# A change to a kernel

A Trainium2 kernel in raw Bass. Each change is traced through the code before it is run; then its result is given, and at the end why.

## The inputs

From the reference program:

~~~python
D_MODEL = 1024
BATCH = 1
SEQ = 256
DEPTH = 2
GRID_W = 64
N_MEM = 256
HEAD_DIM = 64
N_MIX_HEADS = D_MODEL // HEAD_DIM
ML_HEADS = (3 * N_MIX_HEADS) // 8
NA_HEADS = (N_MIX_HEADS - ML_HEADS) // 2
GLA_HEADS = N_MIX_HEADS - ML_HEADS - NA_HEADS
ML_DIM = ML_HEADS * HEAD_DIM
NA_DIM = NA_HEADS * HEAD_DIM
GLA_DK = HEAD_DIM // 2
GLA_KDIM = GLA_HEADS * GLA_DK
GLA_VDIM = GLA_HEADS * HEAD_DIM
D_MIX = ML_DIM + NA_DIM + GLA_VDIM
GLA_RANK = 16
GLA_TAU = 16.0
NA_KH_MAX = 8
NA_KW = 16
ML_CHUNK = 128
GLA_CHUNK = 64
X_HEADS = 4
X_HEAD_DIM = D_MODEL // X_HEADS
D_FF = ((8 * D_MODEL // 3 + 127) // 128) * 128
EPS = 1e-6
IN_SIZES = (ML_DIM, ML_DIM, ML_DIM, ML_DIM, 4 * ML_HEADS,
            NA_DIM, NA_DIM, NA_DIM,
            GLA_KDIM, GLA_KDIM, GLA_VDIM, GLA_VDIM, 2 * GLA_RANK)
IN_COLS = sum(IN_SIZES)
kernel_name = 'hybrid_mlstm_natten_gla_encoder'
~~~

The reference program's inputs, by name, type and shape:

~~~text
x: float32 [1, 256, 1024]
mem: float32 [1, 256, 1024]
mix_norm_g: float32 [2, 1024]
w_in: float32 [2, 1024, 3512]
ml_conv_w: float32 [2, 3, 768]
ml_conv_b: float32 [2, 768]
ml_gate_b: float32 [2, 4, 6]
ml_norm_g: float32 [2, 384]
na_rpb: float32 [2, 5, 15, 31]
gla_a_w2: float32 [2, 2, 16, 160]
gla_a_b: float32 [2, 2, 160]
gla_norm_g: float32 [2, 320]
w_out: float32 [2, 1024, 1024]
xattn_norm_g: float32 [2, 1024]
mem_norm_g: float32 [2, 1024]
w_xq: float32 [2, 1024, 1024]
w_xk: float32 [2, 1024, 1024]
w_xv: float32 [2, 1024, 1024]
w_xo: float32 [2, 1024, 1024]
ffn_norm_g: float32 [2, 1024]
w_up: float32 [2, 1024, 5632]
ffn_conv_w: float32 [2, 3, 2816]
ffn_conv_b: float32 [2, 2816]
w_down: float32 [2, 2816, 1024]
final_norm_g: float32 [1024]
~~~

## The kernel

This version passes the check below. Parts that the changes do not touch are left out, as marked.

~~~python
from contextlib import ExitStack
import concourse.bass as bass
from concourse import mybir
F32 = mybir.dt.float32
F32R = mybir.dt.float32r
ALU = mybir.AluOpType
ACT = mybir.ActivationFunctionType
AX = mybir.AxisListType
P = 128
DM, T, DEPTH = 1024, 256, 2
GW, DH = 64, 64
MLH, NAH, GLH = 6, 5, 5
ML, NA, GK, GV = MLH * DH, NAH * DH, GLH * 32, GLH * DH
TT, KT = T // P, DM // P
# ... lines 15 to 86 left out
def layer_events(l):
    j = []
    def job(name, bank, unit=None, at=l):
        j.append(((at, name), bank, unit and (at, unit)))
    def used(unit):
        j.append((None, None, (l, unit)))
    def tm(name, banks):
        used(name + "a")
# ... lines 95 to 106 stand in the diff
    job("gp", 1)
    job("z0", 2)
    job("z1", 3)
# ... lines 110 to 184 left out
    NA_FILL[_l] = ((), (4,), (5,), (6,), (7,), (), ())
XATTN = (("xs", 0), ("xs", 1), ("xs", 2), ("xt", 0), ("xs", 3), ("xt", 1), ("xo_", 0), ("xt", 2), ("xo_", 1),
         ("xt", 3), ("xo_", 2), ("xo_", 3))
# ... lines 188 to 194 stand in the diff
    if l == 0:
        s += [f"mt_{i}" for i in range(4)]
    s += ["v0", "v1"]
# ... lines 198 to 234 left out
for _e, _names in zip("AD", ([x for l in range(DEPTH) for x in layer_drains(l)[i]] for i in range(2))):
# ... lines 236 to 247 left out
R_MIX, R_XN, R_MN, R_FN, R_MG = 0, 8, 16, 24, 32
R_CW, R_CB, R_GB = 40, 58, 64
RA = 68
RB_W, RB_B, RB = 0, 66, 88
ARENA = 8192
KEEP = 4096
def build(nc, a, out):
    with ExitStack() as ctx:
        def sb(name, shape, dt=F32):
            return ctx.enter_context(nc.sbuf_tensor(name, shape, dt))
        def sem(name):
            return ctx.enter_context(nc.semaphore(name))
# ... lines 260 to 263 left out
        tmb = sb("tmb", [P, TT, DM])
# ... lines 265 to 269 left out
        rt = sb("rt", [P, TT])
        ident = sb("ident", [P, P])
# ... lines 272 to 281 left out
        rowa = sb("rowa", [RA, P])
        rowb = sb("rowb", [RB, P])
        pcols = sb("pcols", [P, DEPTH, RA + RB])
# ... lines 285 to 294 left out
        with ExitStack() as mixer:
# ... lines 296 to 299 left out
            gg = mixer.enter_context(nc.sbuf_tensor("gg", [P, TT, GV], F32))
# ... lines 301 to 342 left out
        b1 = carve(4, T, at=0)
        b2 = carve(4, T)
        b3 = carve(4, T)
# ... lines 346 to 348 left out
        at = carve(GLH, 2, TT, LG)
# ... lines 350 to 356 left out
        zc = tmb[:, 1, :].rearrange("p (a b) -> p a b", b=T)
        xp = tmb[:].rearrange("p t (x n) -> p (t x) n", n=T).rearrange("p (h t) n -> p h t n", t=TT)
        mtm = xk[:].rearrange("p a b -> p (a b)").rearrange("p (t c) -> p t c", t=TT)
        gfin = memT[:].rearrange("p a b -> p (a b)")[:, 0:DM]
        mlh = qk[:, 0:3, :].rearrange("p a b -> p (a b)").rearrange("p (t h d) -> p t h d", t=TT, d=DH)
        sq = qk[:, 3:6, :].rearrange("p a b -> p (a b)").rearrange("p (t h d) -> p t h d", t=TT, d=DH)
        glh = bt[:, 0:2].rearrange("p a b c -> p (a b c)")[:, 0:640].rearrange("p (t h d) -> p t h d", t=TT, d=DH)
# ... lines 364 to 378 left out
        te_done = sem("te_done")
        drained = {"A": sem("drained_act"), "D": sem("drained_dve")}
# ... lines 381 to 386 stand in the diff
        rstd_ready = sem("rstd_ready")
        xn_ready = sem("xn_ready")
        memn_ready = sem("memn_ready")
        mixed_ready = sem("mixed_ready")
# ... lines 391 to 393 left out
        gfin_in = sem("gfin_in")
# ... lines 395 to 408 left out
        bc_ready = sem("bc_ready")
        eb_ready = sem("eb_ready")
# ... lines 411 to 416 left out
        fconv_ready = sem("fconv_ready")
        gelu_ready = sem("gelu_ready")
# ... lines 419 to 425 stand in the diff
                (rowa, R_MN, 8, P, lambda l: a["mem_norm_g"][l:l + 1, :].rearrange("o (r c) -> (o r) c", c=P)),
                (rowa, R_FN, 8, P, lambda l: a["ffn_norm_g"][l:l + 1, :].rearrange("o (r c) -> (o r) c", c=P)),
                (rowa, R_MG, 3, P, lambda l: a["ml_norm_g"][l:l + 1, :].rearrange("o (r c) -> (o r) c", c=P)),
# ... lines 429 to 437 left out
        NPRM = len(prow)
        def is_filled(eng, l, name):
            eng.wait_ge(te_done, DONE[l, name])
        def is_used(eng, l, unit):
            eng.wait_ge(te_done, USED[l, unit])
        def is_drained(eng, l, name):
            e, i = DRAIN[l, name]
            eng.wait_ge(drained[e], i)
        def hi_is(eng, l, group, k):
            eng.wait_ge(xhi_ready, KT * GROUPS.index((l, group)) + k + 1)
        def lo_is(eng, l, group, k):
            eng.wait_ge(xlo_ready, KT * GROUPS.index((l, group)) + k + 1)
# ... lines 450 to 453 left out
        def mixed_parts(k):
            lo, hi = k * P, k * P + P
            return [(slice(max(lo, a) - lo, min(hi, b) - lo), v)
                    for a, b, v in ((0, ML, forwards), (ML, ML + NA, backwards), (ML + NA, DM, forwards)) if max(lo, a) < min(hi, b)]
# ... lines 458 to 464 stand in the diff
            for t in range(TT):
                sp.dma_start(h[:, t, :], a["x"][t * P:(t + 1) * P, :]).then_inc(tok_in[t], 16)
            def load(gu):
                if gu >= RING:
                    sp.wait_ge(lo_done, gu - RING + 1)
                (l, _), m, k0, nk, cols = UNITS[gu]
                dst = raw[:, gu % RING, 0:SIZE[gu]].rearrange("p (k n) -> p k n", k=nk)
                src = a[m][l, k0 * P:(k0 + nk) * P, :]
                o = 0
                for c, n in cols:
                    sp.dma_start(dst[:, :, o:o + n], src[:, c:c + n].rearrange("(k p) n -> p k n", p=P)).then_inc(landed[gu % RING], 16)
# ... lines 476 to 482 left out
            for gu in range(U):
                l, name = UNITS[gu][0]
                if name == "mix" and l == 0:
                    sp.wait_ge(const_ready, 1)
                    load_parameters(sp, 0, slice(5, NPRM))
                if name == "nqk4" and l == 0:
                    sp.wait_ge(const_ready, 3)
                    load_gates(0)
                    for t in range(TT):
                        sp.dma_start(mtm[:, t, :], a["mem"][t * P:(t + 1) * P, :]).then_inc(mem_in, 16)
                if name == "nq":
                    if l:
                        sp.wait_ge(mixed_ready, l)
                    for half in range(2):
                        for hh in range(NAH):
                            off = (hh * 15 + 5 - half) * 31 - 48
                            v = a["na_rpb"][l:l + 1]
                            src = bass.AP(v.tensor, v.offset + off, [[1, GW], [31, 6], [1, GW]])
                            sp.dma_start(bt[64 * half:64 * half + 64, hh], src).then_inc(bt_in, 16)
# ... lines 502 to 504 left out
                if name == "gva" and l + 1 < DEPTH:
                    is_filled(sp, l, "z1")
                    is_drained(sp, l, "mix")
                    load_gates(l + 1)
                load(gu)
# ... lines 510 to 518 stand in the diff
        def _(pool):
            g = nc.gpsimd
            n = [0]
# ... lines 522 to 529 left out
            pool.sem_inc(const_ready, 1)
            step(g.memset(ident[:], 0.0))
            sel(ident[:], ALU.not_equal, 1.0, 0, [[-1, P]], 1)
# ... lines 533 to 538 stand in the diff
            for d in range(2):
                for kind in range(2):
                    sel(perm[:, kind, 32 * d:32 * d + MLH], ALU.not_equal, 1.0, -(12 * d + 6 * kind), [[-1, MLH]], 1)
            pool.sem_inc(const_ready, 1)
# ... lines 543 to 548 left out
                sel(win[q, 0:48], ALU.is_ge, NEG, -63 + 8, [[1, 48]], 1)
                sel(win[q, 16:64], ALU.is_ge, NEG, 63 + 7 - 16, [[-1, 48]], -1)
            sel(bdm[:], ALU.is_ge, 0.0, 0, [[-32, 4], [0, DH]], 1)
# ... lines 552 to 557 stand in the diff
            pe.wait_ge(const_ready, 2)
            turns = [0]
            for l in range(DEPTH):
                def bank(name, *shape):
                    return bank_of(l, name, *shape)
                def free(name, at=l):
                    prev = before(at, name)
                    if prev:
                        is_drained(pe, *prev)
# ... lines 567 to 575 left out
                def fm_blocks(name, group, blocks, fresh=False, at=l):
# ... lines 577 to 589 left out
                    if blocks[-1][2] == KT and blocks[-1][0] == WCOLS[UNIT[u]] // P - 1:
                        last.then_inc(te_done, 1)
                def fm_alternating(name, group, fresh):
# ... lines 593 to 603 left out
                    last.then_inc(te_done, 1)
                def fm_unit(name, group, fresh=False):
                    fm_blocks(name, group, [(f, 0, KT) for f in range(WCOLS[UNIT[l, name]] // P)], fresh)
                def tm_half(unit, half, names, n, group, fresh=False, tokens=(0, 1), ks=range(4)):
# ... lines 608 to 610 left out
                    for t in tokens:
# ... lines 612 to 620 left out
                        if (half == "b" or t == TT - 1) and k == 3:
                            last.then_inc(te_done, 1)
                def tm_alternating(unit, names, n, group, fresh):
# ... lines 624 to 634 left out
                    last.then_inc(te_done, 1)
# ... lines 636 to 643 left out
                def turn_tokens(group, t):
                    turns[0] += 1
                    pe.wait_ge(xn_ready, turns[0])
                    for i in range(4):
                        for k in (i, i + 4):
                            last = nc.tensor.transpose(turned_bank(l, group, k)[:, t * P:(t + 1) * P], tmb[:, t, k * P:(k + 1) * P], ident[:])
# ... lines 650 to 656 stand in the diff
                if l:
                    fm_blocks("xk1", "prev_nmem", [(0, 0, KT)])
                for i in range(4):
# ... lines 660 to 672 stand in the diff
                pe.wait_ge(const_ready, 5)
                free("gp")
                is_drained(pe, l, "mix")
                mm(bank("gp")[0:64, 0:T], perm[:, 0, :], gsb[:, :], start=True, stop=True)
                mm(bank("gp")[0:64, T:2 * T], perm[:, 1, :], gsb[:, :], start=True, stop=True).then_inc(te_done, 1)
                pe.wait_ge(gate_in, 16 * 3 * (l + 1))
                for z in range(2):
# ... lines 680 to 682 left out
                    last.then_inc(te_done, 1)
                fm_unit("qk1", "n1")
                fm_unit("qk2", "n1")
                if l == 0:
                    pe.wait_ge(memn_ready, TT)
                    for i in range(4):
# ... lines 689 to 694 left out
                        last.then_inc(te_done, 1)
# ... lines 696 to 701 left out
                last.then_inc(te_done, 1)
                for hh in range(MLH + 1):
                    if hh < MLH:
# ... lines 705 to 709 left out
                        last.then_inc(te_done, 1)
                    if hh:
                        g = hh - 1
                        is_drained(pe, l, f"mls{g}")
# ... lines 714 to 720 left out
                        last.then_inc(te_done, 1)
# ... lines 722 to 918 left out
        def _(act):
            A = nc.scalar.activation
            nlink = [0]
            def link(ins):
                nlink[0] += 1
                ins.then_inc(act_chain, 1)
                act.wait_ge(act_chain, nlink[0])
            def drain(ins):
                ins.then_inc(drained["A"], 1)
            def table(f):
                A(spare[:, :], eps[:, :], f)
            def square(t, n, junk=tmb):
# ... lines 931 to 934 left out
                else:
                    A(rt[:, t:t + 1], ss[:, t, 1:2], ACT.Sqrt, scale=1.0 / DM, bias=ss[:, t, 0:1]).then_inc(rstd_ready, 1)
            def square_all(src, t):
                link(A(tmb[:, t, :], src[:, t, :], ACT.Square, accum_out=ss[:, t, 0:1]))
                A(rt[:, t:t + 1], ss[:, t, 0:1], ACT.Sqrt, scale=1.0 / DM, bias=eps[:, :]).then_inc(rstd_ready, 1)
            nhi = [0]
            def hi_upto(l, unit):
                while nhi[0] <= UNIT[l, unit]:
# ... lines 943 to 946 left out
                    A(whi[:, gu % RING, 0:SIZE[gu]], raw[:, gu % RING, 0:SIZE[gu]], ACT.Copy).then_inc(hi_done, 1)
# ... lines 948 to 954 left out
            for l in range(DEPTH):
                pcol = pcols[:, l, :]
                def bank(name, *shape):
                    return bank_of(l, name, *shape)
                def split_hi(unit):
                    hi_upto(l, unit)
# ... lines 961 to 967 left out
                def memory_hi(group, at, ks):
                    for k in ks:
                        A(PAIR[group][0][:, k, :], memT[:, k, :], ACT.Copy, scale=pcols[:, at, R_MN + k:R_MN + k + 1]).then_inc(xhi_ready, 1)
                def take_xk(at, j):
                    is_filled(act, at, f"xk{j}")
                    drain(A(xk[:, 2 * j:2 * j + 2, :], bank_of(at, f"xk{j}", 2, T), ACT.Copy))
                def take(nm):
# ... lines 975 to 977 left out
                    if nm == "gk":
                        drain(A(gk[:, 0, :], b2T[:, 0, :], ACT.Copy))
                    elif nm == "nq":
                        A(backwards(naq[:, 0, :]), forwards(b2T[:, 0, :]), ACT.Copy, scale=DH ** -0.5)
                        drain(A(backwards(naq[:, 1, :]), forwards(b2T[:, 1, :]), ACT.Copy, scale=DH ** -0.5))
                    elif nm == "nk":
                        drain(A(nak[:, 0:2, :], b2T, ACT.Copy))
                    elif nm[0] == "o":
                        drain(A(eo[:, int(nm[-1]), :], b[:, 0:ML], ACT.Tanh, scale=0.5))
                    elif nm[:2] == "gg":
                        t = int(nm[-1])
                        A(gg[:, t, :], b[:, 0:GV], ACT.Copy)
                        drain(A(eg[:, t, :], b[:, 0:GV], ACT.Tanh, scale=0.5))
                    else:
# ... lines 992 to 998 stand in the diff
                        square(t, n)
                    split_hi("mix")
                    is_drained(act, l - 1, "fd_3")
# ... lines 1002 to 1008 left out
                drain(A(gq[:, 0, :], bank("gq", 2, T)[:, 0, :], ACT.Copy, scale=32 ** -0.5))
# ... lines 1010 to 1014 left out
                def conv(i):
                    is_filled(act, l, f"qk{i}")
                    for f in range(2):
                        j = 2 * i + f
                        last = A(qk[:, j, :], bank(f"qk{i}", 2, T)[:, f, :], ACT.Identity,
                                 scale=pcol[:, R_CW + 6 + j:R_CW + 7 + j], bias=pcol[:, R_CB + j:R_CB + j + 1])
                    last.then_inc(conv_ready, 1)
# ... lines 1022 to 1027 stand in the diff
                drain(A(gk[0:32, 1, :], b[64:96, 0:T], ACT.Copy))
                split_hi("qk1")
                conv(0)
# ... lines 1031 to 1033 left out
                drain(A(nak[0:64, 2, :], b[64:128, 0:T], ACT.Copy))
                act.wait_ge(const_ready, 5)
                for z in range(2):
# ... lines 1037 to 1040 left out
                    drain(last)
                split_hi("va")
                act.wait_ge(gates_ready, l + 1)
# ... lines 1044 to 1062 stand in the diff
                split_hi("nk")
                is_drained(act, l, "gt")
                for d in range(2):
# ... lines 1066 to 1068 left out
                for hh in range(MLH + 1):
                    if hh < MLH:
                        is_drained(act, l, f"mlb{hh}")
                        A(E[:, hh % 2, :], E[:, hh % 2, :], ACT.Exp).then_inc(e_ready, 1)
                    if hh:
                        g = hh - 1
                        is_filled(act, l, f"mlo{g}")
                        drain(A(hraw[:, :, :, g, :], bank(f"mlo{g}")[:, 0:260].rearrange("p (t d e) -> p t d e", t=TT, d=2), ACT.Copy))
                    if hh < MLH:
                        for i, nm in enumerate(ML_FILL[hh]):
                            if i < len(ahead[hh]):
                                split_hi(ahead[hh][i])
                            take(nm)
                for hh in range(NAH + 2):
# ... lines 1083 to 1088 stand in the diff
                            for t in range(TT):
                                last = A(np_[:, n % 2, t, :], np_[:, n % 2, t, :], ACT.Exp, scale=-1.0,
                                         bias=nmax[:, 2 * n + t:2 * n + t + 1], accum_out=nsum[:, 2 * n + t:2 * n + t + 1])
                            last.then_inc(np_ready, 1)
                    if hh == 0:
                        split_hi("xk2" if l else "xk0")
                        is_used(act, l, "gga")
                        memory_hi("mem", l, range(4))
                        take("gg0")
# ... lines 1098 to 1107 stand in the diff
                            take_xk(l, i // 2)
                def head_root(v, i):
                    act.wait_ge(hsum_ready, 2 * l + i)
                    A(v, v, ACT.Sqrt, scale=1.0 / DH, bias=eps[:, :]).then_inc(hroot_ready, 1)
# ... lines 1112 to 1115 left out
                drain(A(xv[:, 0, 0:512], bank("xv0_0"), ACT.Copy))
                for i in range(4):
                    is_filled(act, l, f"go{i}")
                    q = slice(64 * (i % 2), 64 * (i % 2) + 64)
                    drain(A(glh[q, i // 2].rearrange("p h d -> p (h d)"), bank(f"go{i}")[q, 0:GV], ACT.Copy))
                split_hi("wo0a")
                is_filled(act, l, "xv0_1")
                drain(A(xv[:, 1, 0:512], bank("xv0_1"), ACT.Copy))
# ... lines 1124 to 1133 left out
                for t in range(TT):
                    is_drained(act, l, f"wo0{t}")
# ... lines 1136 to 1138 left out
                for t in range(TT):
                    is_drained(act, l, f"wo1{t}")
                    square(t, 1)
                is_filled(act, l, "xv1_0")
                drain(A(xv[:, 0, 512:1024], bank("xv1_0"), ACT.Copy))
                turned("n2", R_XN)
                is_filled(act, l, "xv1_1")
                drain(A(xv[:, 1, 512:1024], bank("xv1_1"), ACT.Copy))
# ... lines 1147 to 1149 left out
                for i in range(4):
# ... lines 1151 to 1154 left out
                    drain(A(xq[:, 2 * i:2 * i + 2, :], bank(f"xq{i}", 2, T), ACT.Copy, scale=XD ** -0.5))
                def soft(hh):
# ... lines 1157 to 1160 left out
                    drain(last)
                def turned_soft(hh):
                    is_filled(act, l, f"xt{hh}")
                    drain(A(xpt[:, hh].rearrange("p a b -> p (a b)"), bank(f"xt{hh}"), ACT.Copy))
                def head_hi(hh):
                    is_filled(act, l, f"xo_{hh}")
                    A(xhi[:, 2 * hh:2 * hh + 2, :], bank(f"xo_{hh}", 2, T), ACT.Copy).then_inc(xhi_ready, 2)
# ... lines 1168 to 1181 left out
                for t in range(TT):
                    is_drained(act, l, f"xw0{t}")
# ... lines 1184 to 1187 left out
                for t in range(TT):
                    is_drained(act, l, f"xw1{t}")
# ... lines 1190 to 1193 left out
                for p in range(NP):
# ... lines 1195 to 1199 left out
                    for f in range(2):
                        j = 2 * p + f
                        last = A(fy[:, p % 2, f, :], bank(f"fa{p}", 2, T)[:, f, :], ACT.Identity,
                                 scale=pcol[:, RA + RB_W + 22 + j:RA + RB_W + 23 + j], bias=pcol[:, RA + RB_B + j:RA + RB_B + j + 1])
                    last.then_inc(fconv_ready, 1)
                    split_hi((f"fa{p + 1}" if p else "fg1") if p + 1 < NP else f"fd{p}")
                    is_drained(act, l, f"fa{p}")
                    A(fy[:, p % 2], fy[:, p % 2], ACT.Gelu_apprx_tanh).then_inc(gelu_ready, 1)
                    is_drained(act, l, f"fg{p}")
                    A(fhi[:, p % 2], fu[:, p % 2], ACT.Copy).then_inc(fhi_ready, 1)
                table(ACT.Sqrt)
                if l + 1 < DEPTH:
                    hi_upto(l + 1, "xk1")
            for t in range(TT):
# ... lines 1214 to 1224 stand in the diff
            ts, tt, stt = V.tensor_scalar, V.tensor_tensor, V.scalar_tensor_tensor
            dve.wait_ge(const_ready, 2)
            for half in range(2):
# ... lines 1228 to 1230 left out
            def link(ins):
                nlink[0] += 1
                ins.then_inc(dve_chain, 1)
                dve.wait_ge(dve_chain, nlink[0])
            def drain(ins):
                ins.then_inc(drained["D"], 1)
            nroot = [0]
            def root_ready(t):
                nroot[0] += 1
                dve.wait_ge(rstd_ready, nroot[0])
            def inverse_root(t):
                root_ready(t)
                link(V.reciprocal(rt[:, t:t + 1], rt[:, t:t + 1]))
            def normed(t):
                inverse_root(t)
                ts(tmb[:, t, :], h[:, t, :], rt[:, t:t + 1], None, ALU.mult).then_inc(xn_ready, 1)
            nlo = [0]
            def lo_upto(l, unit):
                while nlo[0] <= UNIT[l, unit]:
# ... lines 1250 to 1252 left out
                    tt(wlo[:, gu % RING, 0:n_], raw[:, gu % RING, 0:n_], whi[:, gu % RING, 0:n_], ALU.subtract).then_inc(lo_done, 1)
                    nlo[0] += 1
            for l in range(DEPTH):
                pcol = pcols[:, l, :]
                def bank(name, *shape):
                    return bank_of(l, name, *shape)
                def split_lo(unit):
                    lo_upto(l, unit)
# ... lines 1261 to 1267 left out
                def memory_lo(group, at, ks):
                    hi, lo = PAIR[group]
                    for k in ks:
                        hi_is(dve, l, group, k)
                        stt(lo[:, k, :], memT[:, k, :], pcols[:, at, R_MN + k:R_MN + k + 1], hi[:, k, :], ALU.mult, ALU.subtract
# ... lines 1273 to 1279 stand in the diff
                    hh = h[:, t, n * 512:(n + 1) * 512]
                    drain(tt(hh, hh, bank(f"{name}{n}{t}"), ALU.add))
                if l == 0:
# ... lines 1283 to 1291 stand in the diff
                    for t in range(TT):
                        inverse_root(t)
                        ts(mtm[:, t, :], mtm[:, t, :], rt[:, t:t + 1], None, ALU.mult).then_inc(memn_ready, 1)
                split_lo("qk1")
                def conv(i):
                    dve.wait_ge(conv_ready, 3 * l + i + 1)
                    y = qk[:, 2 * i:2 * i + 2, :]
                    b = bank(f"qk{i}", 2, T)
                    for f in range(2):
                        j = 2 * i + f
                        ins = stt(y[:, f, 1:T], b[:, f, 0:T - 1], pcol[:, R_CW + j:R_CW + j + 1], y[:, f, 1:T], ALU.mult, ALU.add)
                    link(ins)
                    for f in range(2):
                        j = 2 * i + f
                        ins = stt(y[:, f, 0:T - 1], b[:, f, 1:T], pcol[:, R_CW + 12 + j:R_CW + 13 + j], y[:, f, 0:T - 1], ALU.mult, ALU.add)
                    drain(ins)
# ... lines 1308 to 1310 left out
                V.tensor_copy(gI[:, :], bank("gp")[0:64, 0:T])
                drain(V.tensor_copy(gF[:, :], bank("gp")[0:64, T:2 * T]))
                is_drained(dve, l, "gp")
# ... lines 1314 to 1319 stand in the diff
                V.tensor_tensor_scan(gB[0:32, :], ones[0:32, :], gF[0:32, :], 0.0, ALU.mult, ALU.add)
                link(V.tensor_tensor_scan(gB[32:64, ::-1], ones[32:64, :], gF[32:64, ::-1], 0.0, ALU.mult, ALU.add))
                link(tt(gI[:, :], gI[:, :], gB[:, :], ALU.subtract))
                V.tensor_tensor_scan(gA[0:32, :], gI[0:32, :], gI[0:32, :], 0.0, ALU.max, ALU.max)
                link(V.tensor_tensor_scan(gA[32:64, ::-1], gI[32:64, ::-1], gI[32:64, ::-1], 0.0, ALU.max, ALU.max))
                link(tt(gB[:, :], gB[:, :], gA[:, :], ALU.add))
# ... lines 1326 to 1332 stand in the diff
                    y = qk[:, 2 * i:2 * i + 2, :]
                    stt(y, qe[:, 2 * i:2 * i + 2, :], 1.0, y, ALU.add, ALU.mult).then_inc(qk_ready, 1)
                split_lo("nq")
                is_filled(dve, l, "gt")
                drain(V.tensor_copy(gt[:].rearrange("p t k c -> p (t k) c"), bank("gt", 4, P)[:, :, 0:64]))
                is_drained(dve, l, "gt")
                ahead = ("nk", "gk", "nvb", "gva", "oa", "gga")
                between = {4: "gvb", 5: "ob"}
                for hh in range(MLH):
# ... lines 1342 to 1349 left out
                    drain(stt(e[:, 512:768], nb[:, 1, :], aj(1, 1), mlm[:, 1, :], ALU.add, ALU.min))
# ... lines 1351 to 1359 left out
                    drain(stt(w[:, 512:768], s[:, 1, :], sc, e[:, 512:768], ALU.mult, ALU.mult))
# ... lines 1361 to 1364 left out
                    if hh == 1:
# ... lines 1366 to 1368 left out
                        V.tensor_tensor_scan(bc[:, 1023:511:-1], reset[:], la[:, 1023:511:-1], 0.0, ALU.mult, ALU.add).then_inc(bc_ready, 1)
                    if hh == 2:
                        dve.wait_ge(bt_in, 16 * 2 * NAH * (l + 1))
                        bv = bt[:].rearrange("p a b c -> p (a b) c")
                        tt(bv, bv, win[:].rearrange("p (o c) -> p o c", o=1).broadcast_to([P, 6 * NAH, GW]), ALU.min).then_inc(bias_ready, 1)
                def head_squares(v, squares, n, nh):
                    link(tt(squares, v, v, ALU.mult))
                    V.reduce_sum(hs[:, n:n + 2 * nh].rearrange("p (t h) -> p t h", t=TT), squares, AX.X).then_inc(hsum_ready, 1)
                def scaled(v, n, c, width, gate, i, gain):
                    dve.wait_ge(hroot_ready, 2 * l + i)
                    nh = width // DH
                    s = hs[:, n:n + 2 * nh]
                    link(V.reciprocal(s, s))
                    link(ts(s, s, 0.5, None, ALU.mult))
                    s = s.rearrange("p (t h o) -> p t h o", t=TT, o=1)
                    for t in range(TT):
                        ins = tt(v[:, t], v[:, t], s[:, t].broadcast_to([P, nh, DH]), ALU.mult)
                    link(ins)
                    return stt(tmb[:, :, c:c + width], gate[:], gain, v.rearrange("p t h d -> p t (h d)"), ALU.add, ALU.mult)
                for hh in range(NAH + 2):
                    if hh >= 2:
                        g = hh - 2
                        dve.wait_ge(np_ready, NAH * l + g + 1)
                        link(V.reciprocal(nsum[:, 2 * g:2 * g + 2], nsum[:, 2 * g:2 * g + 2]))
                        is_filled(dve, l, f"nao{g}")
# ... lines 1394 to 1396 left out
                        drain(last)
                    if hh < NAH and hh % 2 == 0:
                        if hh == 0:
                            dve.wait_ge(bias_ready, l + 1)
                        for n in range(hh, min(hh + 2, NAH)):
# ... lines 1402 to 1406 left out
                            drain(last)
                    if hh == 0:
                        split_lo("ggb")
                        is_drained(dve, l, f"mlo{MLH - 1}")
# ... lines 1411 to 1413 left out
                        link(tt(den[:, :], den[:, :], em[:].rearrange("p t d h -> p (t d h)"), ALU.max))
                        link(V.reciprocal(den[:, :], den[:, :]))
                        split_lo("xk2" if l else "xk0")
# ... lines 1417 to 1424 stand in the diff
                        for d in range(2):
# ... lines 1426 to 1433 stand in the diff
                            e = cv(b1)[:, :, (LG - 1) * (1 - d):(LG - 1) * (1 - d) + 1]
                            last = tt(cv(b4), cv(b3), e.broadcast_to([P, 2 * NCH, LG]), ALU.mult)
# ... lines 1436 to 1441 left out
                drain(V.tensor_copy(ktx[:].rearrange("p a b c -> p (a b c)"), bank("kt0")))
                is_filled(dve, l, "kt1")
                drain(V.tensor_copy(kty[:].rearrange("p a b c -> p (a b) c"), bank("kt1", 4, P)[:, :, 0:32]))
                if l + 1 < DEPTH:
                    parameters("next_par", l + 1)
                for i in range(4):
# ... lines 1448 to 1451 left out
                    drain(last)
# ... lines 1453 to 1465 left out
                dve.sem_inc(drained["D"], 4)
# ... lines 1467 to 1476 left out
                split_lo("xv1a")
                scaled(mlh, 0, 0, ML, eo, 1, 1.0)
# ... lines 1479 to 1487 stand in the diff
                        last = stt(forwards(ylo[r, k, :]), v(turned_bank(l, "mx", k)[r, :]), pcol[r, R_MG + k:R_MG + k + 1],
                                   forwards(yhi[r, k, :]), ALU.mult, ALU.subtract)
# ... lines 1490 to 1505 left out
                def most(hh):
                    is_filled(dve, l, f"xs{hh}")
                    V.tensor_reduce(nmax[:, 2 * hh:2 * hh + 2], bank(f"xs{hh}", TT, T), AX.X, ALU.max, negate=True).then_inc(xmax_ready, 1)
                def shares(g):
                    is_drained(dve, l, f"xs{g}")
# ... lines 1511 to 1514 left out
                def head_lo(hh):
                    hi_is(dve, l, "xo", 2 * hh + 1)
                    tt(xlo[:, 2 * hh:2 * hh + 2, :], bank(f"xo_{hh}", 2, T), xhi[:, 2 * hh:2 * hh + 2, :], ALU.subtract).then_inc(xlo_ready, 2)
# ... lines 1518 to 1538 left out
                for p in range(NP):
# ... lines 1540 to 1551 left out
                    drain(ins)
                    split_lo((f"fa{p + 1}" if p else "fg1") if p + 1 < NP else f"fd{p}")
                    dve.wait_ge(gelu_ready, NP * l + p + 1)
                    is_filled(dve, l, f"fg{p}")
                    drain(tt(fu[:, p % 2], bank(f"fg{p}", 2, T), y, ALU.mult))
                    dve.wait_ge(fhi_ready, NP * l + p + 1)
# ... lines 1558 to 1587 stand in the diff
def kernel(**inputs):
    import concourse.bacc as bacc
    import numpy as np
# ... lines 1591 to 1603 left out
~~~

## The check

Each version is built for the chip and then run in the instruction-level simulator with its race detector on. The run must end, and the outputs must be finite and agree with the reference within bounds. A version can fail by a data race, a semaphore race, a deadlock, NaN or inf, wrong values, a read of memory that it has not written, or a refusal by the build. The simulator fills memory that was never written with NaN and refuses most reads of bytes that still belong to an earlier tile.

## Change 1, to the kernel above

~~~diff
--- before.py
+++ after.py
@@ -95,12 +95,14 @@
         job(name + "0", banks[0])
         job(name + "1", banks[1], name + "b")
     if l == 0:
-        job("par", 7)
+        job("mixrow", 0)
     for i in range(4):
         job(f"n1_{i}", 2 + i)
     if l:
         job("xk1", 0, "xk1")
     job("gq", 1, "gq")
+    if l == 0:
+        job("par", 0)
     job("mix", 6, "mix")
     job("qk0", 7, "qk0")
     job("nqk4", 0, "nqk4")
@@ -188,7 +190,7 @@
 def layer_drains(l):
     s, v = [], []
     if l == 0:
-        v.append("par")
+        v += ["mixrow", "par"]
     s += ["xk1"] if l else []
     s += ["gq", "mix", "nqk4", "z0", "z1"]
     v += ["qk0", "gp", "qk1", "qk2", "gt"]
@@ -381,6 +383,7 @@
         const_ready = sem("const_ready")
         tok_in = [sem(f"tok_in{t}") for t in range(TT)]
         mem_in = sem("mem_in")
+        mixrow_in = sem("mixrow_in")
         prm_in = sem("prm_in")
         gate_in = sem("gate_in")
         bt_in = sem("bt_in")
@@ -419,7 +422,9 @@
         fhi_ready = sem("fhi_ready")
         flo_ready = sem("flo_ready")
         gained_ready = sem("gained_ready")
-        fin_ready = [sem(f"fin_ready{t}") for t in range(TT)]
+        inv_ready = sem("inv_ready")
+        fin_ready = sem("fin_ready")
+        last_ready = sem("last_ready")
         stored = sem("stored")
         prow = [(rowa, R_MIX, 8, P, lambda l: a["mix_norm_g"][l:l + 1, :].rearrange("o (r c) -> (o r) c", c=P)),
                 (rowa, R_XN, 8, P, lambda l: a["xattn_norm_g"][l:l + 1, :].rearrange("o (r c) -> (o r) c", c=P)),
@@ -458,7 +463,7 @@
         def load_parameters(eng, l, rows=slice(None)):
             for tile, r, n, c, src in prow[rows]:
                 at = slice(*c) if isinstance(c, tuple) else slice(0, c)
-                eng.dma_start(tile[r:r + n, at], src(l)).then_inc(prm_in, 16)
+                eng.dma_start(tile[r:r + n, at], src(l)).then_inc(mixrow_in if l == 0 and r == R_MIX and tile is rowa else prm_in, 16)
         block = ctx.enter_context(nc.Block())
         @block.sync
         def _(sp):
@@ -510,9 +515,9 @@
             lo_is(sp, DEPTH - 1, "mem", KT - 1)
             hi_is(sp, DEPTH - 1, "mem", KT - 1)
             sp.dma_start(gfin, bass.AP(a["final_norm_g"].tensor, 0, [[0, P], [1, DM]])).then_inc(gfin_in, 16)
-            for t, n in ((0, 0), (1, 0), (1, 1)):
+            for i, (t, n) in enumerate(((0, 0), (0, 1), (1, 0))):
                 c = slice(512 * n, 512 * n + 512)
-                sp.wait_ge(fin_ready[t], n + 1)
+                sp.wait_ge(fin_ready, i + 1)
                 sp.dma_start(out[t * P:(t + 1) * P, c], tmb[:, t, c]).then_inc(stored, 16)
             sp.wait_ge(stored, 16 * 2 * TT)
         @block.gpsimd
@@ -533,6 +538,7 @@
             pool.sem_inc(const_ready, 1)
             step(g.memset(w2[:], 0.0))
             pool.sem_inc(const_ready, 1)
+            pool.wait_ge(xn_ready, TT)
             for v, x in ((gq, 0.0), (gk, 0.0), (perm, 0.0), (mlm, 0.0), (glm, 1.0), (bdm, 1.0), (win, 3e38),
                          (ones, 1.0), (reset, 1.0), (mv, 1.0)):
                 step(g.memset(v[:], x))
@@ -552,6 +558,11 @@
             sel(bdm[:], ALU.is_ge, 0.0, 31, [[32, 4], [0, DH]], -1)
             step(g.memset(reset[:].rearrange("p (c n) -> p c n", n=LG)[:, :, 0:1], 0.0))
             pool.sem_inc(const_ready, 1)
+            pool.wait_ge(gfin_in, 16)
+            for i in (0, 2, 1, 3):
+                t, c = i % 2, slice(512 * (i // 2), 512 * (i // 2) + 512)
+                is_drained(pool, DEPTH - 1, f"fd_{i}")
+                g.tensor_tensor(tmb[:, t, c], h[:, t, c], gfin[:, c], ALU.mult).then_inc(gained_ready, 1)
         @block.tensor
         def _(pe):
             mm = nc.tensor.matmul
@@ -650,7 +661,7 @@
                         if t == TT - 1:
                             last.then_inc(te_done, 1)
                 def parameters(name, at):
-                    pe.wait_ge(prm_in, 16 * NPRM * (at + 1))
+                    pe.wait_ge(prm_in, 16 * (NPRM * (at + 1) - 1))
                     free(name)
                     nc.tensor.transpose(bank(name)[:, 0:RA], rowa[:, :], ident[0:RA, 0:RA])
                     nc.tensor.transpose(bank(name)[:, P:P + RB], rowb[:, :], ident[0:RB, 0:RB]).then_inc(te_done, 1)
@@ -660,13 +671,16 @@
                     free(f"n1_{i}")
                 turn_tokens("n1", 0)
                 if l == 0:
-                    parameters("par", 0)
+                    pe.wait_ge(mixrow_in, 16)
+                    nc.tensor.transpose(bank("mixrow")[:, 0:8], rowa[0:8, :], ident[0:8, 0:8]).then_inc(te_done, 1)
                 else:
                     fm_blocks("xk1", "prev_nmem", [(1, 0, 4)])
                 turn_tokens("n1", 1)
                 if l:
                     fm_blocks("xk1", "prev_nmem", [(1, 4, KT)])
                 fm_unit("gq", "n1", True)
+                if l == 0:
+                    parameters("par", 0)
                 fm_unit("mix", "n1")
                 fm_unit("qk0", "n1")
                 fm_unit("nqk4", "n1")
@@ -992,7 +1006,7 @@
                         drain(A((nav if nm[:2] == "nv" else gv)[:, int(nm[-1]), :], b[:, 0:GV], ACT.Copy))
                 split_hi("gq")
                 if l == 0:
-                    is_drained(act, l, "par")
+                    is_drained(act, l, "mixrow")
                 else:
                     for t, n in ((0, 0), (0, 1), (1, 0)):
                         is_drained(act, l - 1, f"fd_{2 * n + t}")
@@ -1022,6 +1036,8 @@
                 act.wait_ge(gate_in, 16 * 3 * (l + 1))
                 is_filled(act, l, "mix")
                 b = bank("mix")
+                if l == 0:
+                    is_drained(act, l, "par")
                 A(gsb[:, :], b[0:24, 0:T], ACT.Identity, bias=gbias[:, :])
                 A(gaT[96:128, :], b[96:128, 0:T], ACT.Copy)
                 A(gq[0:32, 1, :], b[32:64, 0:T], ACT.Copy, scale=32 ** -0.5)
@@ -1044,19 +1060,20 @@
                 A(gE[:, :], gE[:, :], ACT.Exp)
                 act.wait_ge(zb_ready, l + 1)
                 link(A(zb, zb, ACT.Exp))
+                conv(1)
                 split_hi("vb")
                 A(gE[:, :], gE[:, :], ACT.Ln, bias=ones[0:64, 0:1]).then_inc(gln_ready, 1)
                 A(zb, zb, ACT.Ln, bias=ones[:, 0:1]).then_inc(zl_ready, 1)
-                conv(1)
                 conv(2)
                 if l == 0:
                     for i in range(4):
                         is_filled(act, l, f"mt_{i}")
                         drain(A(memT[:, 2 * i:2 * i + 2, :], bank(f"mt_{i}", 2, T), ACT.Copy))
                 for i in range(3):
+                    if i == 1:
+                        split_hi("nq")
                     is_drained(act, l, f"qk{i}")
                     A(qe[:, 2 * i:2 * i + 2, :], qk[:, 2 * i:2 * i + 2, :], ACT.Tanh, scale=0.5).then_inc(tanh_ready, 1)
-                split_hi("nq")
                 for t in range(TT):
                     is_filled(act, l, f"v{t}")
                     drain(A(mv[:, t, :, 0:DH], bank(f"v{t}")[:, 0:ML].rearrange("p (h d) -> p h d", d=DH), ACT.Copy))
@@ -1083,6 +1100,14 @@
                     if 1 <= hh <= NAH:
                         is_filled(act, l, f"nat{hh - 1}")
                         drain(A(npt[:, (hh - 1) % 2].rearrange("p a b c -> p (a b c)"), bank(f"nat{hh - 1}"), ACT.Copy))
+                    if hh == 1:
+                        if l == 0:
+                            split_hi("xk1")
+                        act.wait_ge(bc_ready, l + 1)
+                        A(b1[:], zc, ACT.Exp, scale=1.0 / 16).then_inc(eb_ready, 1)
+                        A(b3[:], zc, ACT.Exp, scale=-1.0 / 16).then_inc(eb_ready, 1)
+                    if hh == 2 and l:
+                        split_hi("xk3")
                     if hh < NAH and hh % 2 == 0:
                         for n in range(hh, min(hh + 2, NAH)):
                             is_drained(act, l, f"nas{n}")
@@ -1098,10 +1123,6 @@
                         is_used(act, l, "ggb")
                         memory_hi("mem", l, range(4, KT))
                         take("gg1")
-                        act.wait_ge(bc_ready, l + 1)
-                        A(b1[:], zc, ACT.Exp, scale=1.0 / 16).then_inc(eb_ready, 1)
-                        A(b3[:], zc, ACT.Exp, scale=-1.0 / 16).then_inc(eb_ready, 1)
-                        split_hi("xk3" if l else "xk1")
                     for i in NA_FILL[l][hh]:
                         if i % 2:
                             split_hi({1: "xk2", 3: "xk3", 5: "xv0a", 7: "xv0b"}[i])
@@ -1214,11 +1235,11 @@
                 for n in range(2):
                     is_drained(act, DEPTH - 1, f"fd_{2 * n + t}")
                     square(t, n, xv)
-                act.wait_ge(gained_ready, 2)
-                c = slice(512 * t, 512 * t + 512)
-                A(tmb[:, 0, c], tmb[:, 0, c], ACT.Copy, scale=rt[:, 0:1]).then_inc(fin_ready[0], 1)
-            act.wait_ge(fin_ready[0], 2)
-            act.dma_start(out[0:P, 512:1024], tmb[:, 0, 512:1024]).then_inc(stored, 16)
+            act.wait_ge(inv_ready, 1)
+            act.wait_ge(gained_ready, 2 * TT)
+            A(tmb[:, 1, 512:1024], tmb[:, 1, 512:1024], ACT.Copy, scale=rt[:, 1:2]).then_inc(last_ready, 1)
+            act.wait_ge(last_ready, 1)
+            act.dma_start(out[P:2 * P, 512:1024], tmb[:, 1, 512:1024]).then_inc(stored, 16)
         @block.vector
         def _(dve):
             V = nc.vector
@@ -1273,7 +1294,8 @@
                             ).then_inc(xlo_ready, 1)
                 def parameters(name, at):
                     is_filled(dve, l, name)
-                    V.tensor_copy(pcols[:, at, 0:RA], bank(name)[:, 0:RA])
+                    first = 0 if at else 8
+                    V.tensor_copy(pcols[:, at, first:RA], bank(name)[:, first:RA])
                     drain(V.tensor_copy(pcols[:, at, RA:RA + RB], bank(name)[:, P:P + RB]))
                 def added(name, n, t):
                     is_filled(dve, l, f"{name}{n}{t}")
@@ -1283,9 +1305,12 @@
                     for t in range(TT):
                         dve.wait_ge(tok_in[t], 16)
                         normed(t)
-                    parameters("par", 0)
+                    is_filled(dve, l, "mixrow")
+                    drain(V.tensor_copy(pcols[:, 0, 0:8], bank("mixrow")[:, 0:8]))
                     split_lo("gq")
                 turned("n1", R_MIX)
+                if l == 0:
+                    parameters("par", 0)
                 split_lo("nqk4")
                 if l == 0:
                     dve.wait_ge(mem_in, 16 * TT)
@@ -1314,6 +1339,8 @@
                 stt(gE[:, :], gF[:, :], -1.0, gF[:, :], ALU.mult, ALU.min).then_inc(gates_ready, 1)
                 is_drained(dve, l, "z1")
                 stt(zb, zs[:], -1.0, zs[:], ALU.mult, ALU.min).then_inc(zb_ready, 1)
+                split_lo("va")
+                conv(1)
                 split_lo("vb")
                 dve.wait_ge(gln_ready, l + 1)
                 link(stt(gF[:, :], gF[:, :], 0.0, gE[:, :], ALU.min, ALU.subtract))
@@ -1326,7 +1353,6 @@
                 link(ts(gA[:, :], gA[:, :], -1.0, None, ALU.mult))
                 link(V.tensor_copy(gsplit[0:64, :], gA[:, :]))
                 tt(gsplit[64:128, :], gA[:, :], gsplit[0:64, :], ALU.subtract).then_inc(scan_ready, 1)
-                conv(1)
                 conv(2)
                 for i in range(3):
                     dve.wait_ge(tanh_ready, 3 * l + i + 1)
@@ -1417,8 +1443,8 @@
                         memory_lo("mem", l, range(KT))
                         link(tt(hr[:, :, 0:DH], hr[:, :, 0:DH], den[:].rearrange("p (n o) -> p n o", o=1).broadcast_to([P, 24, DH]), ALU.mult))
                         link(tt(mlh, hraw[:, :, 0, :, 0:DH], hraw[:, :, 1, :, 0:DH], ALU.add))
-                    if hh == 1:
-                        split_lo("xk3" if l else "xk1")
+                    if hh == 1 and l == 0:
+                        split_lo("xk1")
                     if hh == 2:
                         dve.wait_ge(eb_ready, 2 * l + 2)
                         is_drained(dve, l, "gk")
@@ -1426,8 +1452,7 @@
                             tt(b2[:, 2 * d:2 * d + 2, :], gq[:], b1[:, 2 * d:2 * d + 2, :], ALU.mult)
                             ins = tt(b3[:, 2 * d:2 * d + 2, :], gk[:], b3[:, 2 * d:2 * d + 2, :], ALU.mult)
                         link(ins)
-                        if l == 0:
-                            split_lo("xk2")
+                        split_lo("xk3" if l else "xk2")
                     if hh == 3:
                         for d in range(2):
                             cv = lambda v: v[:, 2 * d:2 * d + 2, :].rearrange("p a (c n) -> p (a c) n", n=LG)
@@ -1479,9 +1504,8 @@
                 link(stt(gg[:], eg[:], 1.0, gg[:], ALU.add, ALU.mult))
                 is_drained(dve, l, "go3")
                 head_squares(glh, glq, 12, GLH)
+                scaled(glh, 12, ML + NA, GV, gg, 2, 0.0).then_inc(mixed_ready, 1)
                 split_lo("wo0a")
-                scaled(glh, 12, ML + NA, GV, gg, 2, 0.0).then_inc(mixed_ready, 1)
-                split_lo("wo0b")
                 for k in range(KT):
                     hi_is(dve, l, "mx", k)
                     for r, v in mixed_parts(k):
@@ -1558,30 +1582,28 @@
                     tt(flo[:, p % 2], fu[:, p % 2], fhi[:, p % 2], ALU.subtract).then_inc(flo_ready, 1)
                 if l + 1 < DEPTH:
                     lo_upto(l + 1, "gq")
-                def with_gain(t):
-                    return tt(tmb[:, t, :], h[:, t, :], gfin, ALU.mult)
+                def finished(t, n):
+                    c = slice(512 * n, 512 * n + 512)
+                    dve.wait_ge(gained_ready, TT * t + n + 1)
+                    ts(tmb[:, t, c], tmb[:, t, c], rt[:, t:t + 1], None, ALU.mult).then_inc(fin_ready, 1)
                 for i in (0, 2, 1, 3):
                     n, t = i // 2, i % 2
+                    if i == 3 and l + 1 == DEPTH:
+                        inverse_root(0)
+                        finished(0, 0)
                     is_filled(dve, l, f"fd_{i}")
                     hh = h[:, t, n * 512:(n + 1) * 512]
                     drain(tt(hh, hh, bank(f"fd_{i}"), ALU.add))
-                    if i == 2 and l + 1 == DEPTH:
-                        dve.wait_ge(gfin_in, 16)
-                        is_drained(dve, l, "fd_2")
-                        with_gain(0).then_inc(gained_ready, 1)
-                        root_ready(0)
-                        V.reciprocal(rt[:, 0:1], rt[:, 0:1]).then_inc(gained_ready, 1)
                 if l + 1 < DEPTH:
                     normed(0)
                     lo_upto(l + 1, "mix")
                     normed(1)
                 else:
-                    is_drained(dve, l, "fd_3")
-                    link(with_gain(1))
-                    inverse_root(1)
-                    for n in range(2):
-                        c = slice(512 * n, 512 * n + 512)
-                        ts(tmb[:, 1, c], tmb[:, 1, c], rt[:, 1:2], None, ALU.mult).then_inc(fin_ready[1], 1)
+                    finished(0, 1)
+                    root_ready(1)
+                    link(V.reciprocal(rt[:, 1:2], rt[:, 1:2]))
+                    dve.sem_inc(inv_ready, 1)
+                    finished(1, 0)
 _INS = ["x", "mem", "mix_norm_g", "w_in", "ml_conv_w", "ml_conv_b", "ml_gate_b", "ml_norm_g", "na_rpb", "gla_a_w2",
         "gla_a_b", "gla_norm_g", "w_out", "xattn_norm_g", "mem_norm_g", "w_xq", "w_xk", "w_xv", "w_xo", "ffn_norm_g",
         "w_up", "ffn_conv_w", "ffn_conv_b", "w_down", "final_norm_g"]
~~~

### Trace

1. Hunks in order.
 - Jobs: `mixrow` takes bank 0 at l=0. `par` moves from bank 7 to bank 0 and follows `gq`.
 - Drains: DVE list starts `mixrow`, `par`.
 - Semaphores: `mixrow_in`, `inv_ready`, `last_ready` are new; `fin_ready` becomes one semaphore.
 - `load_parameters`: row R_MIX of layer 0 raises `mixrow_in`.
 - SP stores: (0,0), (0,1), (1,0) on `fin_ready` 1, 2, 3.
 - Pool: waits `xn_ready` 2 before the large memsets; at the end four multiplies into `tmb`.
 - PE: `prm_in` count less one; an 8-row transpose; `par` after `gq`.
 - ACT: waits `mixrow`, later `par`; `conv(1)` earlier; `nq` split inside the tanh loop; the `zc` exps move to hh=1; xk1/xk3 splits move; new tail.
 - DVE: the `par` copy is split; `conv(1)` earlier; `va` split added; xk3 split moves; `wo0a` split moves and `wo0b` goes; new tail.

2. Do the te_done numbers still match PE? Job order at l=0 is mixrow 1, n1_0..3 at 2..5, gq 6, par 7, mix 8. PE issues turn t=0 (no increment, since only `t == TT - 1` increments), the mixrow transpose, turn t=1 with four increments, gq, par, mix. Same order.

3. Banks. mixrow is the first user of bank 0, so the absent `free` leaves nobody to wait for. par calls `free`, whose predecessor is mixrow, drained by DVE. nqk4 on bank 0 then follows par. qk0 has bank 7 to itself at l=0 as first user. The 8-row transpose writes [128, 8] from `rowa[0:8, :]` with `ident[0:8, 0:8]`: legal shapes.

4. Parameter counts. One of the NPRM layer-0 loads now raises `mixrow_in` by 16. The rest give 16*(NPRM-1), what par waits for. Layer 1 adds NPRM more, total 16*(2*NPRM-1), equal to `16 * (NPRM * (at + 1) - 1)` at at=1. par's transpose also reads rows 0-7; PE waited for `mixrow_in` 16 earlier in its own stream.

5. Who writes `pcols` before each read? ACT `turned("n1")` follows `is_drained(act, l, "mixrow")`. DVE's lo half follows ACT's hi increments, which come after that drain. DVE then copies columns 8 on. ACT's first visible read of later columns, `conv(0)`, is behind `is_drained(act, l, "par")`. next_par has at=1, so `first` is 0 and column 0 is filled.

6. Cycle at the start? DVE in `parameters("par", 0)` needs PE's par, which needs gq (splits hi and lo of gq done, n1 done) and prm_in. SP issues the remaining rows at unit mix, after const_ready 1 only. Nothing there needs DVE past par. DVE drains are mixrow, par, then qk0: the list agrees.

7. Pool waits `xn_ready` 2 after const_ready 3. `normed` needs const_ready 2 on DVE, tokens, and ACT's roots. ACT's opening wait is left out; its visible wait for 5 comes after mix. SP's const_ready 3 is already given. The delayed memset of `gq` must precede ACT's write to it; no const_ready value was renumbered, so a const_ready wait of 4 or more still covers it, but that line is omitted. PE's `perm` use waits for 5. DVE's use of `ones` follows `gln_ready`, raised by ACT after its own wait for 5.

8. conv(1). ACT needs qk1 filled, then raises conv_ready to 3l+2; order 0, 1, 2 is kept. DVE issues gates_ready and zb_ready first, then splits va, whose hi copy ACT does before waiting for gates_ready. DVE waits 3l+2, drains qk1, splits vb, waits gln_ready. ACT after conv(1) splits vb and gives gln_ready. No loop. DVE drains remain qk0, gp, qk1, qk2, gt. ACT's Ln on `zb` and `gE` follows the earlier `link`, whose wait also stands for the prior Exp on that FIFO engine.

9. `split_hi("nq")` before tanh 1: could it need something tanh 1 releases? Its raw data needs lo_done of units before nq, and DVE split vb before its scans. Its ring slot needs PE progress on units before nq. DVE drains qk1 and qk2 ahead of its tanh waits, and ACT drains `mt_` before the loop. Nothing printed makes those matmuls depend on tanh 1. RING is left out.

10. Exps at hh=1. ACT: nat0, then xk1 split (l=0), then bc_ready, exps giving eb_ready 2l+2. DVE at hh=1 waits only for hi of xk1, and at hh=2 for eb_ready. np_ready for heads 0 and 1 was given at ACT hh=0. In layer 1 ACT splits xk3 at hh=2 before its nas waits; DVE splits lo of it at hh=2 after the `b3` products. PE's use of xk3 belongs to fill 6 at hh=3, after that. `zc` keeps its contents: DVE's `scaled` writes `tmb` only after the hh loop, which passed eb_ready.

11. wo splits. `scaled` now precedes `split_lo("wo0a")`; mixed_ready no longer waits on that weight's low half. Removing `split_lo("wo0b")` raises the question who makes its low half before DVE waits for a wo0 bank. `lo_upto` is cumulative, so any later unit's call covers it; lines 1490 to 1505 are left out, and no printed line shows DVE waiting on wo0 first. Open, not a shown fault.

12. Tail, Pool. Order i=0,2,1,3 is (t,n) = (0,0), (0,1), (1,0), (1,1), gained 1, 2, 3, 4. Each follows `gfin_in` 16 and the matching fd drain. Operands are SBUF fp32, so Pool's lack of a PSUM path does not matter. Old readers of `tmb` (PE transposes) precede fd fills. ACT's squares use `xv` as junk, so they do not touch `tmb`.

13. Tail, DVE. At i=3 tile 0's halves are drained (i=0, 2), so ACT's squares and root for t=0 can finish without fd_3. inverse_root(0) counts a root; root_ready(1) the next: two in all, as before. `finished` waits 1, 2, 3 for (0,0), (0,1), (1,0), giving fin_ready 1, 2, 3, as SP waits. Each in-place product reads `rt` after a completed `link`.

14. Tail, ACT. `dve.sem_inc(inv_ready, 1)` is sequencer work, but `link` has already waited for the reciprocal to complete. ACT waits gained 4, scales (1,1), waits last_ready, stores. The stores total 3+1, so stored reaches 64 = 16*2*TT. DVE never writes that quarter.

15. Forecast: no printed line gives a race or a cycle. The riskiest new access is the Pool write into `tmb` with its in-place scaling on DVE and ACT, closed by `dve.wait_ge(gained_ready, TT * t + n + 1)` and `act.wait_ge(gained_ready, 2 * TT)`. Leftover doubt is a hang through the removed wo0b split or Pool's xn_ready wait, both resting on unprinted lines. A pass is expected.

Verdict before the run: it passes the check (chance of passing: 80 in 100).

### Result

The version failed with a data race.

~~~text
RaceCondition: Single-core race (core 0)
WRITE(tmb) without proper synchronization with prior op READ(tmb) which is Activation instruction #116, but this WRITE is only synchronized with Activation instructions through #114.
Prior Instruction I-7263 : ACT Activation out=[dt.float32@arena_set+2048:[[8192, 128], [1, 1024]]] in=[dt.float32@tmb_set+1024:[[2048, 128], [1, 1024]], 0, -0.0625, 0] func=ActivationFunctionType.Exp  update:S[eb_ready]++1
Current Instruction I-8593 : DVE TensorScalarPtr out=[dt.float32@tmb_set+1408:[[2048, 128], [1, 64]]] in=[dt.float32@bank4_set+64:[[512, 128], [1, 64]], dt.float32@nsum_set+1:[[10, 128], [1, 1]]] op0=AluOpType.mult reverse0=False op1=AluOpType.bypass reverse1=False apply_transpose=False is_tensor_scalar_addr=False is_scalar_tensor_tensor=False is_tensor_tensor_scan=False negate_second_output=False  update:S[drained_dve]++1
~~~

## Trying a fix

ACT's second Exp, `A(b3[:], zc, ...)` with scale -0.0625, reads `tmb` from +1024. DVE's multiply by `nsum` writes `tmb` at +1408, which is token tile 1, column 384 = `ML`: head 0's NATTEN output, inside `zc`. DVE reaches it at hh=2 through `np_ready` and `nao0`, which likely follows the drain of `nat0`. Before the change the exps stood at hh=0, ahead of that drain; change 1's exp lines under `if hh == 1:` put them behind it. The wait for `eb_ready` comes only later in DVE's hh=2, and step 10 counted only `scaled` as a writer. The repair must order both exps before the head output in both layers. Moving DVE's existing wait up does that and leaves ACT's new order alone.

~~~diff
--- before.py
+++ after.py
@@ -1418,4 +1418,6 @@
                         link(V.reciprocal(nsum[:, 2 * g:2 * g + 2], nsum[:, 2 * g:2 * g + 2]))
                         is_filled(dve, l, f"nao{g}")
+                        if hh == 2:
+                            dve.wait_ge(eb_ready, 2 * l + 2)
                         for t in range(TT):
                             last = ts(tmb[:, t, ML + g * DH:ML + (g + 1) * DH], bank(f"nao{g}")[:, t * DH:(t + 1) * DH],
@@ -1447,5 +1449,4 @@
                         split_lo("xk1")
                     if hh == 2:
-                        dve.wait_ge(eb_ready, 2 * l + 2)
                         is_drained(dve, l, "gk")
                         for d in range(2):
~~~

The count 2l+2 covers both exps before DVE's first write into `zc`, and later heads follow in program order. The `b2` and `b3` products stay behind the same wait. A cycle is not seen: after `nat0`, ACT needs only `bc_ready`, given earlier by DVE, and at l=0 the xk1 split, which DVE already awaited at hh=1. The remaining doubt is a second fault that the race hid, in layer 1, the wo0b split or the new tail. Chance of passing: 80 in 100.

The patched version passed the check.

The run confirms that the moved wait closes the race and that no second fault showed in layer 1, the wo0b split or the tail; the patched version was not run on a chip. It cures the fault, since both exps are counted. It orders both exps before head 0's writes to both token tiles. Only the write to token tile 1 touches `zc`, so the order it adds for token tile 0 is more than the race asks for. Putting the exps above the `nat0` drain in ACT's `hh == 1` is likely another cure, resting on left-out PE lines.

## Why change 1 failed

The rule that decides the case is that a read must be complete before another engine overwrites its bytes. It comes from the message; the Trainium skill's architecture overview calls unsynced access to the same memory a real hazard. Before the change ACT's strict FIFO put the exps ahead of the `nat0` drain, so the wait for `nao0`, likely through PE, covered them. A chip could feed overwritten values to the exps, depending on timing (not run).

The trace in hindsight. Step 10 went wrong: "`zc` keeps its contents: DVE's `scaled` writes `tmb` only after the hh loop, which passed eb_ready." It assumed `scaled` was the only writer of `tmb` in that phase. The two visible calls cover `0` to `ML` and `ML + NA` onward, while `mixed_parts` treats `ML` to `ML + NA` as part of the same mixed row. Those columns need another writer, and the loop's `is_filled(dve, l, f"nao{g}")` with the `nsum` reciprocal and `drain(last)` is the natural one, at `hh = 2`, above the place where the `eb_ready` wait stood.

The same step noted that `np_ready` for heads 0 and 1 comes at ACT `hh=0`. It did not ask what ordered the exps before `nao0` once they stood behind the `nat0` drain.

Step 15's forecast falls with it, and its choice of the final Pool writes as riskiest missed this place. Its doubts over the removed wo0b split and Pool's `xn_ready` wait did not come true: the patched version keeps both and passed.

To carry over. When a read is moved later on its queue past a semaphore increment, find every later writer of that buffer, including ones implied by column ranges, and check that its wait still covers the read. A wait placed lower in the same loop trip protects nothing above it.
